# A change to a kernel

A Trainium2 kernel in Tile for eight cores. Each change is traced through the code before it is run; then its result is given, and at the end why.

## The inputs

From the reference program:

~~~python
D_MODEL = 2048
BATCH = 1
SEQ = 256
DEPTH = 2
N_HEADS = 8
N_KV_HEADS = 2
HEAD_DIM = 128
GQA_GROUP = N_HEADS // N_KV_HEADS
ATTN_WIDTH = N_HEADS * HEAD_DIM
KV_WIDTH = N_KV_HEADS * HEAD_DIM
Q_BLOCK = 128
ROPE_THETA = 10000.0
ROPE_PAIRS = HEAD_DIM // 4
N_FOURIER_GROUPS = 8
FOURIER_GROUP_CH = 128
FOURIER_WIDTH = N_FOURIER_GROUPS * FOURIER_GROUP_CH
OFF_Q = 0
OFF_K = OFF_Q + ATTN_WIDTH
OFF_V = OFF_K + KV_WIDTH
OFF_F = OFF_V + KV_WIDTH
OFF_GA = OFF_F + FOURIER_WIDTH
OFF_GF = OFF_GA + D_MODEL
IN_WIDTH = OFF_GF + D_MODEL
D_FF = 5632
CONV_W = 3
N_META = 16
GRID_W = 64
NORM_EPS = 1e-6
kernel_name = "hybrid_gqa_fourier_convffn_encoder"
_drawn_inputs = setup_float32
def setup_float32(seed: int = 0) -> dict:
    key = jax.random.key(0)
    ks = jax.random.split(key, 16)
    f32 = jnp.float32
    n = lambda k, shape, fan_in: jax.random.normal(k, shape, f32) * (fan_in ** -0.5)
    return {
        "x": jax.random.normal(ks[0], (BATCH, SEQ, D_MODEL), f32),
        "meta_tokens": jax.random.normal(ks[1], (N_META, D_MODEL), f32),
        "norm_mix": 1.0 + 0.05 * jax.random.normal(ks[2], (DEPTH, D_MODEL), f32),
        "norm_ffn": 1.0 + 0.05 * jax.random.normal(ks[3], (DEPTH, D_MODEL), f32),
        "w_in": n(ks[4], (DEPTH, D_MODEL, IN_WIDTH), D_MODEL),
        "b_gate": 0.02 * jax.random.normal(ks[5], (DEPTH, 2 * D_MODEL), f32),
        "q_norm": 1.0 + 0.05 * jax.random.normal(ks[6], (DEPTH, HEAD_DIM), f32),
        "k_norm": 1.0 + 0.05 * jax.random.normal(ks[7], (DEPTH, HEAD_DIM), f32),
        "w_attn_br": n(ks[8], (DEPTH, ATTN_WIDTH, D_MODEL), ATTN_WIDTH),
        "w_four": n(ks[9], (DEPTH, FOURIER_WIDTH, D_MODEL), FOURIER_WIDTH),
        "w_out": n(ks[10], (DEPTH, D_MODEL, D_MODEL), D_MODEL),
        "w_up": n(ks[11], (DEPTH, D_MODEL, 2 * D_FF), D_MODEL),
        "w_conv": n(ks[12], (DEPTH, CONV_W, D_FF), CONV_W),
        "b_conv": 0.02 * jax.random.normal(ks[13], (DEPTH, D_FF), f32),
        "w_down": n(ks[14], (DEPTH, D_FF, D_MODEL), D_FF),
    }
def setup_float32(seed=0):
    import zlib
    import numpy as np
    out = dict(_drawn_inputs(seed))
    spreads = {}
    factors = {'b_gate': 8.0, 'q_norm': 8.0, 'k_norm': 8.0, 'b_conv': 4.121}
    for name, (base, spread) in spreads.items():
        noise = np.random.default_rng([zlib.crc32(name.encode()), seed]).standard_normal(out[name].shape)
        drawn = base * np.exp(spread * noise) if base else spread * noise
        out[name] = __import__('jax').numpy.asarray(drawn.astype(out[name].dtype))
    for name, factor in factors.items():
        out[name] = (out[name] * factor).astype(out[name].dtype)
    return out
def setup_inputs():
    return {k: jnp.asarray(v).astype(jnp.bfloat16) for k, v in setup_float32(0).items()}
~~~

## The kernel

This version passes the check below. Parts that the changes do not touch are left out, as marked.

~~~python
from contextlib import ExitStack
import numpy as np
import concourse.bass as bass
from concourse import mybir
from concourse.masks import make_identity
BF = mybir.dt.bfloat16
FH = mybir.dt.float16
F32 = mybir.dt.float32
AF = mybir.ActivationFunctionType
OP = mybir.AluOpType
AX = mybir.AxisListType
E = mybir.EngineType
L = 272
D = 2048
EPS = 1e-6
ALL = ("core_a", "core_b", "hbm")
KT = [(0, 128), (128, 128), (256, 16)]
NMAX = 146
RNG = [
    dict(win=[(0, 146), (146, 272)], mid=[(0, 146), (146, 272)], out=[(0, 145), (145, 272)]),
    dict(win=[(0, 145), (145, 272)], mid=[(15, 145), (145, 272)], out=[(16, 144), (144, 272)]),
]
LOADS_IN_FLIGHT = 3
def input_shard_spec():
    return {
        "w_attn_br": (None, None, ALL),
        "w_four": (None, None, ALL),
        "w_out": (None, None, ALL),
        "w_down": (None, None, ALL),
        "norm_ffn": (None, ALL),
        "w_conv": (None, None, ALL),
        "b_conv": (None, ALL),
    }
def _constants():
    rows = np.concatenate([np.zeros(16), np.repeat(np.arange(4), 64)])
    cols = np.concatenate([np.zeros(16), np.tile(np.arange(64), 4)])
# ... lines 37 to 58 left out
    full = np.concatenate([np.eye(128), perm, sel], 1).astype(np.float32)
    return rot, dft, tail, full
def kernel(tc, ins, outs):
    nc = tc.nc
    out = outs[0]
    sp, act, dve, pool, pe = nc.sync, nc.scalar, nc.vector, nc.gpsimd, nc.tensor
    rot_np, dft_np, tail_np, full_np = _constants()
    rot_d = nc.inline_tensor(rot_np, name="c_rot")
    dft_d = nc.inline_tensor(dft_np, name="c_dft")
    tail_d = nc.inline_tensor(tail_np, name="c_tail")
    full_d = nc.inline_tensor(full_np, name="c_full")
    pid = sp.partition_id()
    pidp = pool.partition_id()
    with (
        tc.sbuf_pool(name="const", bufs=1) as cp,
        tc.sbuf_pool(name="wts", bufs=1) as wp,
        tc.sbuf_pool(name="acts", bufs=1) as ap,
        tc.psum_pool(name="ps", bufs=8) as pp,
        ExitStack() as stack,
        ExitStack() as order,
    ):
        order.enter_context(tc.manual_schedule(engines={E.PE, E.Activation, E.DVE, E.Pool}))
        st_pool = tc.sbuf_pool(name="start", bufs=1)
        sta = st_pool.__enter__()
        def psum(name="b"):
            return pp.tile([128, 512], F32, name=name, tag="b")
        def grid(p, k, n):
            return p[:, 0:k * n].rearrange("p (k n) -> p k n", k=k)
        blank = cp.tile([128, 128], BF, name="blank")
        dve.memset(blank[:], 0.0)
        def warm(k):
            p = psum("warm")
            for _ in range(k):
                pe.matmul(p[:, 0:128], blank[:], blank[:], start=True, stop=True)
        warm(30)
        full = cp.tile([128, 272], F32, name="full")
        rot = cp.tile([128, 2 * L], FH, name="rot")
        dft = cp.tile([128, 256 + 4 * L], FH, name="dft")
        tail = cp.tile([128, 2 * L], FH, name="tail")
        xt = sta.tile([128, 2, D], BF, name="xt")
        xm = sta.tile([16, D], BF, name="xm")
        x, meta = ins["x"], ins["meta_tokens"]
        vr0 = cp.tile([16, 128], BF, name="vr0")
        xm2 = sta.tile([128, 256], BF, name="xm2")
        act.dma_start(out=vr0[:], in_=ins["norm_mix"][0].rearrange("(k p) -> k p", p=128))
        for c in (0, 1024):
            sp.dma_start(out=xt[:, 0, c:c + 1024], in_=x[0, 0:128, c:c + 1024])
        act.dma_start(out=full[:], in_=full_d[:, :])
        act.dma_start(out=xm[:], in_=meta[:, :])
        sp.dma_start(out=xt[:, 1], in_=x[0, 128:256])
        act.dma_start(out=xm2[:], in_=meta[:, :].rearrange("t (c f) -> (t c) f", c=8))
        idb = cp.tile([128, 128], BF, name="idb")
        make_identity(nc, idb[:])
        pool.memset(tail[:], 0.0)
        W = {n: wp.tile([128, k, c], BF, name=n) for n, k, c in (
            ("q", 16, 128), ("k", 16, 128), ("v", 16, 128), ("f", 16, 128), ("gf", 16, 256), ("ga", 16, 256),
            ("wf", 8, 256), ("wa", 8, 256), ("wo", 16, 256), ("G0", 16, 256), ("V0", 16, 256),
            ("GV", 16, 896), ("d", 48, 256))}
        loads = []
        def load(dst, src, flight=LOADS_IN_FLIGHT):
            i = sp.dma_start(out=dst, in_=src)
            for dep in [loads[-flight]] if len(loads) >= flight else []:
                tc.add_manual_dep(i.ins, dep.ins.name,
                                  mybir.DependencyInfo(mybir.DependencyClass.Sync, mybir.DependencyReason.DATA),
                                  reason="loads in flight")
            loads.append(i)
        def cols(l, name, src, off, n, base=0, flight=LOADS_IN_FLIGHT):
            t = W[name]
            kk = src.shape[1] // 128
            step = 8 if n < 200 else 4 if n < 300 else 2
            for k0 in range(0, kk, step):
                load(t[:, k0:k0 + step, base:base + n],
                     src[l, k0 * 128:(k0 + step) * 128, bass.ds(off, n)].rearrange("(k p) c -> p k c", p=128), flight)
        wi, wu, wd = ins["w_in"], ins["w_up"], ins["w_down"]
        def load_in(l):
            first = l == 0
            fl = 5 if first else LOADS_IN_FLIGHT
            if first:
                cols(l, "gf", wi, pid * 256 + 4608, 256, flight=fl)
            cols(l, "q", wi, pid * 128, 128, flight=fl)
            if first:
                sp.dma_start(out=rot[:], in_=rot_d[:, :])
            cols(l, "k", wi, (pid // 4) * 128 + 1024, 128, flight=fl)
            cols(l, "v", wi, (pid // 4) * 128 + 1280, 128, flight=fl)
            cols(l, "f", wi, pid * 128 + 1536, 128, flight=fl)
            if first:
                sp.dma_start(out=dft[:], in_=dft_d[:, :])
                sp.dma_start(out=tail[0:16, :], in_=tail_d[:, :])
            else:
                cols(l, "gf", wi, pid * 256 + 4608, 256, flight=fl)
            cols(l, "ga", wi, pid * 256 + 2560, 256, flight=fl)
            cols(l, "wf", ins["w_four"], 0, 256, flight=fl)
            cols(l, "wa", ins["w_attn_br"], 0, 256, flight=fl)
            cols(l, "wo", ins["w_out"], 0, 256, flight=fl)
        def load_up(l, part):
            if part == 0:
                cols(l, "G0", wu, pid * 704, 256)
            else:
                cols(l, "GV", wu, pid * 704 + 256, 448)
                cols(l, "GV", wu, pid * 704 + 5632, 448, base=448)
                cols(l, "V0", wu, pid * 704 + 448 + 5632, 256)
        def load_down(l):
            for r in range(8):
                load(W["d"][:, 6 * r:6 * r + 5], wd[l, r * 704:r * 704 + 640].rearrange("(k p) c -> p k c", p=128))
            load(W["d"][0:64, 5:48:6], wd[l].rearrange("(r x) c -> x r c", r=8)[640:704])
        load_in(0)
        load_up(0, 0)
# ... lines 166 to 168 left out
        idh = cp.tile([128, 128], FH, name="idh")
        oneb = cp.tile([128, 128], BF, name="oneb")
        ones128 = cp.tile([128, 128], BF, name="ones128")
        one8 = cp.tile([8, 128], F32, name="one8")
        one32 = cp.tile([128, 128], F32, name="one32")
        epsb = cp.tile([128, 1], F32, name="epsb")
        dummy = cp.tile([128, 1], F32, name="dummy")
        ss = ap.tile([128, 3], F32, name="ss")
        pool.memset(epsb[:], EPS)
        pool.memset(oneb[:], 1.0)
        pool.memset(ones128[:], 1.0 / 128)
        pool.memset(one8[:], 1.0 / 2048)
        pool.memset(one32[:], 1.0)
        vr1 = cp.tile([18, 128], BF, name="vr1")
        vr2 = cp.tile([88, 64], BF, name="vr2")
        AC = [ap.tile([128, 6 * NMAX], BF, name=f"ac{i}") for i in range(2)]
        xo = AC[0][:, 0:512].rearrange("p (t c) -> p t c", t=2)
        xmo = AC[1][0:16, 0:256]
        for l in range(2):
            for g in range(2):
                r = 4 * l + 2 * g
                pool.dma_start(out=vr1[r:r + 2, :],
                               in_=ins["b_gate"][l, bass.ds(pidp * 256 + 2048 * g, 256)].rearrange("(k p) -> k p", p=128))
        pool.dma_start(out=vr1[8:10, :], in_=ins["q_norm"][:, :])
        pool.dma_start(out=vr1[10:12, :], in_=ins["k_norm"][:, :])
        pool.dma_start(out=vr1[12:16, :], in_=ins["norm_ffn"][:, :].rearrange("l (k p) -> (l k) p", p=128))
        pool.dma_start(out=vr1[16:18, :], in_=ins["norm_mix"][1, bass.ds(pidp * 256, 256)].rearrange("(k p) -> k p", p=128))
        pool.dma_start(out=vr2[0:66, :], in_=ins["w_conv"][:, :, :].flatten().rearrange("(r c) -> r c", c=64))
        pool.dma_start(out=vr2[66:88, :], in_=ins["b_conv"][:, :].flatten().rearrange("(r c) -> r c", c=64))
        pool.dma_start(out=xo, in_=x[0, :, bass.ds(pidp * 256, 256)].rearrange("(t p) c -> p t c", p=128))
        pool.dma_start(out=xmo, in_=meta[:, bass.ds(pidp * 256, 256)])
        cosT, sinT = rot[:, 0:L], rot[:, L:2 * L]
        cs = dft[:, 0:256]
        cl2 = dft[:, 256:].rearrange("p (t s n) -> p t s n", t=2, s=2)
        cl3 = tail[:].rearrange("p (s n) -> p s n", s=2)
        cl = lambda i, s: cl2[:, i, s] if i < 2 else cl3[:, s]
        def preload(func):
            act.activation(out=dummy[:], in_=epsb[:], func=func)
        g0 = cp.tile([128, 16], F32, name="g0")
        psv = psum("psv")
        pe.matmul(psv[:, 0:16], vr0[:], idb[0:16, 0:16], start=True, stop=True)
        dve.tensor_copy(out=g0[:], in_=psv[:, 0:16])
        dve.tensor_copy(out=idh[:], in_=idb[:])
        h0 = ap.tile([128, 16, L], FH, name="h0")
        junk = [sta.tile([128, D], BF, name=f"junk{i}") for i in range(2)]
# ... lines 214 to 238 left out
        XT = [(xt[:, 0], 128, 16, 0), (xt[:, 1], 128, 144, 1), (xm, 16, 0, 2)]
# ... lines 240 to 244 left out
        rp = ap.tile([128, L], F32, name="rp")
        rpi = ap.tile([128, L], F32, name="rpi")
        cc_ = ap.tile([128, L], F32, name="cc_")
        dgs = [sta.tile([128, 128], F32, name=f"dg32{i}") for i in range(3)]
# ... lines 249 to 251 left out
        def first_scale():
            p = psum("prp")
            for s, n, o, i in XT:
                pe.matmul(p[:, o:o + n], one32[:], dgs[i][:, 0:n], start=True, stop=True)
            act.activation(out=cc_[:], in_=p[:, 0:L], func=AF.Abs_reciprocal_sqrt, scale=1.0 / D, bias=epsb[:])
            dve.tensor_scalar(out=rpi[:], in0=p[:, 0:L], scalar1=1.0 / D, scalar2=EPS, op0=OP.mult, op1=OP.add)
            dve.tensor_tensor(out=rpi[:], in0=rpi[:], in1=cc_[:], op=OP.mult)
            pool.tensor_copy(out=rp[:], in_=cc_[:])
            psv2 = psum("psv2")
            pe.matmul(psv2[:, 0:18], vr1[:], idb[0:18, 0:18], start=True, stop=True)
            dve.tensor_copy(out=vec[:], in_=psv2[:, 0:18])
            dve.tensor_scalar(out=vec[:, 0:8], in0=vec[:, 0:8], scalar1=0.5, scalar2=None, op0=OP.mult)
            dve.tensor_scalar(out=vec[:, 8:10], in0=vec[:, 8:10], scalar1=float(128 ** -0.5), scalar2=None, op0=OP.mult)
        def rotated_gains():
            psg = psum("psg")
            pe.matmul(psg[:, 0:4], perm32, vec[:, 8:12], start=True, stop=True)
            dve.tensor_copy(out=gp[:], in_=psg[:, 0:4])
        vec = cp.tile([128, 18], F32, name="vec")
        gp = cp.tile([128, 4], F32, name="gp")
        cw = cp.tile([128, 8, 6], F32, name="cw")
        def small_late():
            psc = psum("psc")
            idg = idb[0:88, 0:88].rearrange("p (g b) -> p g b", b=11)
            pe.matmul(grid(psc, 8, 6)[0:64], vr2[:], idg[:, :, 0:11:2], start=True, stop=True)
            pe.matmul(grid(psc, 8, 6)[64:128, :, 0:5], vr2[:], idg[:, :, 1:11:2], start=True, stop=True)
            dve.tensor_copy(out=cw[0:64], in_=grid(psc, 8, 6)[0:64])
            dve.tensor_copy(out=cw[64:128, :, 0:5], in_=grid(psc, 8, 6)[64:128, :, 0:5])
            for j in range(2):
                p = psum("pr")
                for n, o, i in ((128, 16, 0), (128, 144, 1), (16, 0, 2)):
                    src_ = xmo[:, j * 128:(j + 1) * 128] if n == 16 else xo[:, i, j * 128:(j + 1) * 128]
                    pe.matmul(p[:, o:o + n], src_, idb[:n, :n], start=True, stop=True)
                act.copy(out=hs[:, j], in_=p[:, 0:L])
        hs = ap.tile([128, 2, L], F32, name="hs")
        gr = ap.tile([128, 2, L], F32, name="gr")
        st_pool.__exit__(None, None, None)
        lp = stack.enter_context(tc.sbuf_pool(name="late", bufs=1, reuse_waits="tile"))
        sets = [[ap.tile([128, 16 * NMAX], BF, name=f"set{i}{j}") for j in range(2)] for i in range(3)]
        late = [ap.tile([128, 2048], BF, name=f"late{i}") for i in range(2)]
        ssr = [ap.tile([8, NMAX], F32, name=f"ssr{i}") for i in range(6)]
        AG = "R p f -> S p R f"
        groups = [list(range(8))]
        def slots(t, n, dt=BF, base=0):
            v = t[:] if dt == BF else t[:].bitcast(dt)
            return v[:, base:base + 8 * n].rearrange("p (r f) -> p r f", r=8)
        def f32t(name):
            return lp.tile([128, 2 * NMAX], F32, name=name, tag="f", bufs=6)
        def b16t(name, dt=BF):
            return lp.tile([128, 2 * NMAX], dt, name=name, tag="h", bufs=5)
        def v2(t, n):
            return t[:, 0:2 * n].rearrange("p (k n) -> p k n", k=2)
        def bc2(t, a, b):
            return t[:, a:b].unsqueeze(1).to_broadcast([128, 2, b - a])
        hv = h0[:].rearrange("p k n -> p (k n)")
        U = [hv[:, i * 548:(i + 1) * 548].rearrange("p (k n) -> p k n", k=2) for i in range(3)]
        vb = hv[:, 1644:3276].bitcast(BF).rearrange("p (k n) -> p k n", k=6)
        ZB = [hv[:, 3276 + 292 * i:3276 + 292 * (i + 1)].bitcast(BF) for i in range(3)]
        qk = lp.tile([128, 2, 384], FH, name="qk")
        vf = lp.tile([128, 2, 384], BF, name="vf")
        A = lp.tile([128, 3, 256], BF, name="A")
        V = lp.tile([128, 3, 128], BF, name="V")
        es_ = [lp.tile([128, 3, NMAX], FH, name=f"e{i}") for i in range(2)]
        def clear(late):
            if late:
                pool.memset(W["d"][64:128, 5:48:6], 0.0)
                for i in range(2):
                    pool.memset(AC[i][64:128, 5 * 126:], 0.0)
            else:
                pool.memset(qk[:, :, L:384], 0.0)
                pool.memset(vf[:, :, L:384], 0.0)
                for i in range(2):
                    pool.memset(es_[i][:, 2], 0.0)
        rope = lp.tile([128, 2, 2, L], FH, name="rope")
        rt = [gr[:, i, 0:256] for i in range(2)]
        class Exchange:
            def __init__(self, cc):
                self.cc, self.n = cc, 0
            def sem(self):
                self.n += 1
                return self.cc.sems[self.n - 1]
            def send(self, dst, src, pattern=AG, kind="repeat", sem=None):
                s = sem or self.sem()
                self.cc.remote_dma_broadcast_einops(dst, src, remote_sem=s, **{kind: pattern})
                return s, dst
            def wait(self, token, *more):
                self.cc.wait_inc(token[0], 16 * (1 + len(more)), acquire=[token[1]] + [t[1] for t in more])
        def gains(gcol, rng):
            a, b = rng
            for j in range(2):
                pool.tensor_scalar(out=gr[:, j, a:b], in0=rp[:, a:b], scalar1=vec[:, gcol + j:gcol + j + 1], scalar2=None,
                                   op0=OP.mult)
        def norm_send(ex, rng, buf):
            a, b = rng
            n = b - a
            pay = b16t("pay", FH)
            sq = b16t("sq")
            dve.tensor_tensor(out=v2(pay, n), in0=hs[:, :, a:b], in1=gr[:, :, a:b], op=OP.mult)
            act.activation(out=v2(sq, n), in_=hs[:, :, a:b], func=AF.Square)
            s = ex.sem()
            t1 = ex.send(slots(buf, 2 * n, FH), pay[:, 0:2 * n], sem=s)
            def stats(sbuf):
                p = psum("pss")
                for j in range(2):
                    pe.matmul(p[:, 0:n], oneb[:], v2(sq, n)[:, j], start=j == 0, stop=j == 1)
                st = lp.tile([1, NMAX], F32, name="st", tag="st", bufs=2)
                dve.tensor_copy(out=st[:, 0:n], in_=p[0:1, 0:n])
                return t1, ex.send(sbuf[:, 0:n], st[:, 0:n], "R p f -> S (R p) f", sem=s), sbuf
            return stats
        def norm_recv(ex, rng, token):
            a, b = rng
            n = b - a
            ex.wait(token[0], token[1])
            p = psum("pss2")
            pe.matmul(p[:, 0:n], one8[:], token[2][:, 0:n], start=True, stop=True)
            done = act.activation(out=rp[:, a:b], in_=p[:, 0:n], func=AF.Abs_reciprocal_sqrt, bias=epsb[:])
            dve.tensor_tensor(out=cc_[:, a:b], in0=rp[:, a:b], in1=rpi[:, a:b], op=OP.mult)
            dve.scalar_tensor_tensor(out=rpi[:, a:b], in0=p[:, 0:n], scalar=EPS, in1=rp[:, a:b], op0=OP.add, op1=OP.mult)
            return done
        def mm16(dst, w, m0, rhs, mw=128):
            for k in range(16):
                pe.matmul(dst, w[:, k, m0:m0 + mw], rhs(k), start=k == 0, stop=k == 15)
        def layer(l, ex, hin, arrive):
            win, mid, outr = RNG[l]["win"], RNG[l]["mid"], RNG[l]["out"]
            def rotary():
                for i in range(2):
                    gq = vec[:, 8 + 2 * i + l:9 + 2 * i + l]
                    pool.tensor_scalar(out=rope[:, 0, i], in0=cosT, scalar1=gq, scalar2=None, op0=OP.mult)
                    pool.tensor_scalar(out=rope[:, 1, i], in0=sinT, scalar1=gp[:, 2 * i + l:2 * i + l + 1], scalar2=None,
                                       op0=OP.mult)
            qf, kf = qk[:, 0], qk[:, 1]
            th, gp_ = {}, {}
            def gate_mm(name, h, j):
                a, b = mid[h]
                n = b - a
                if j == 0:
                    gp_[name, h] = psum("pg")
                mm16(grid(gp_[name, h], 2, n)[:, j], W[name], j * 128, lambda k: hin(h, k, a - win[h][0], n))
            def gate_out(name, h):
                a, b = mid[h]
                n = b - a
                t = f32t("tg")
                dve.tensor_tensor(out=v2(t, n), in0=grid(gp_[name, h], 2, n), in1=bc2(cc_, a, b), op=OP.mult)
                o = lp.tile([128, 2 * NMAX], FH, name="th", tag="th", bufs=4)
                for jj in range(2):
                    col = 4 * l + (2 if name == "gf" else 0) + jj
                    act.activation(out=v2(o, n)[:, jj], in_=v2(t, n)[:, jj], func=AF.Tanh, scale=0.5, bias=vec[:, col:col + 1])
                th[name, h] = o
            def gate(name, h, j):
                gate_mm(name, h, j)
                if j == 1:
                    gate_out(name, h)
            wp_ = {}
            def proj(h, pair, j):
                a, b = win[h]
                n = b - a
                if j == 0:
                    wp_[pair, h] = psum("p" + pair)
                p = wp_[pair, h]
                mm16(grid(p, 2, n)[:, j], W[pair[j]], 0, lambda k: hin(h, k, 0, n))
                if j == 1 and pair == "vf":
                    dve.tensor_tensor(out=vf[:, :, a:b], in0=grid(p, 2, n), in1=bc2(cc_, a, b), op=OP.mult)
                if j == 1 and pair == "qk":
                    t = f32t("tqk")
                    dve.tensor_tensor(out=v2(t, n), in0=grid(p, 2, n), in1=bc2(cc_, a, b), op=OP.mult)
                    sq = b16t("sqq")
                    act.activation(out=sq[:, 0:2 * n], in_=t[:, 0:2 * n], func=AF.Square)
                    t1 = f32t("t1")
                    pool.tensor_tensor(out=v2(t1, n), in0=v2(t, n), in1=rope[:, 0, :, a:b], op=OP.mult)
                    return t, sq, t1
            def qk_norm(h, state):
                a, b = win[h]
                n = b - a
                t, sq, t1 = state
                pr = psum("pqr")
                pe.matmul(pr[:, 0:2 * n], perm32, t[:, 0:2 * n], start=True, stop=True)
                ps = psum("pqs")
                pe.matmul(ps[:, 0:2 * n], ones128[:], sq[:, 0:2 * n], start=True, stop=True)
                rs = f32t("rsq")
                act.activation(out=rs[:, 0:2 * n], in_=ps[:, 0:2 * n], func=AF.Abs_reciprocal_sqrt, bias=epsb[:])
                t2 = f32t("t2")
                dve.tensor_tensor(out=v2(t2, n), in0=grid(pr, 2, n), in1=rope[:, 1, :, a:b], op=OP.mult)
                dve.tensor_tensor(out=t2[:, 0:2 * n], in0=t1[:, 0:2 * n], in1=t2[:, 0:2 * n], op=OP.add)
                dve.tensor_tensor(out=qk[:, :, a:b], in0=v2(t2, n), in1=v2(rs, n), op=OP.mult)
            def token_major():
                pa = [psum("pa0"), psum("pa1")]
                for i in range(3):
                    pe.matmul(pa[i // 2][:, (i % 2) * 256:(i % 2) * 256 + 256], vf[:, 1, i * 128:(i + 1) * 128], cs, start=True,
                              stop=True)
                act.copy(out=A[:, 0:2].rearrange("p t c -> p (t c)"), in_=pa[0][:, 0:512])
                dve.tensor_copy(out=A[:, 2], in_=pa[1][:, 0:256])
                pv = psum("pv")
                for i in range(3):
                    pe.matmul(pv[:, i * 128:(i + 1) * 128], vf[:, 0, i * 128:(i + 1) * 128], idb[:], start=True, stop=True)
                act.copy(out=V[:].rearrange("p t c -> p (t c)"), in_=pv[:, 0:384])
            def fourier():
                pf = psum("pf")
                for i in range(3):
                    for s in range(2):
                        pe.matmul(pf[:, 0:L], A[:, i, s * 128:(s + 1) * 128], cl(i, s), start=(i == 0 and s == 0),
                                  stop=(i == 2 and s == 1))
                fr = b16t("fr")
                act.copy(out=fr[:, 0:L], in_=pf[:, 0:L])
                return ex.send(slots(sets[1][0], L), fr[:, 0:L])
            def scores(h):
                a, b = mid[h]
                qt = [(o, min(128, b - o)) for o in range(a, b, 128)]
                dg = []
                for o, m in qt:
                    p = psum("ps")
                    pe.matmul(p[:, 0:L], qf[:, o:o + 128], kf[:, 0:L], start=True, stop=True)
                    mx = lp.tile([128, 1], F32, name="mx", tag="mx", bufs=4)
                    dve.tensor_reduce(out=mx[:], in_=p[:, 0:L], axis=AX.X, op=OP.max)
                    d = lp.tile([128, 128], FH, name="dgh", tag="dgh", bufs=4)
                    dve.tensor_scalar(out=d[:, :m], in0=idh[:, :m], scalar1=mx[:], scalar2=-1.0, op0=OP.mult, op1=OP.mult)
                    dg.append(d)
                return qt, dg
            def weights_T(h, state):
                a, b = mid[h]
                n = b - a
                qt, dg = state
                p01, p2 = psum("pst"), psum("pst2")
                e = es_[h]
                for i in range(3):
                    dst = grid(p01, 2, n)[:, i] if i < 2 else p2[:, 0:n]
                    pe.matmul(dst, kf[:, i * 128:(i + 1) * 128], qf[:, a:b], start=True, stop=False)
                    for (o2, m2), d in zip(qt, dg):
                        pe.matmul(dst[:, o2 - a:o2 - a + m2], oneb[:], d[:, :m2], start=False, stop=o2 == qt[-1][0])
                act.activation(out=e[:, 0:2, 0:n], in_=grid(p01, 2, n), func=AF.Exp)
                act.activation(out=e[:16, 2, 0:n], in_=p2[:16, 0:n], func=AF.Exp)
                return e
            def values(h, e, base):
                a, b = mid[h]
                n = b - a
                po = psum("po")
                for i in range(3):
                    pe.matmul(grid(po, 2, n)[:, 1], oneb[:], e[:, i, 0:n], start=i == 0, stop=i == 2)
                for i in range(3):
                    pe.matmul(grid(po, 2, n)[:, 0], V[:, i], e[:, i, 0:n], start=i == 0, stop=i == 2)
                rc = f32t("rc")
                dve.reciprocal(out=rc[:, 0:n], in_=grid(po, 2, n)[:, 1])
                at = b16t("at")
                dve.tensor_tensor(out=at[:, 0:n], in0=grid(po, 2, n)[:, 0], in1=rc[:, 0:n], op=OP.mult)
                return ex.send(slots(sets[1][1], n, base=base), at[:, 0:n])
            units = lambda *gh: [(g, h, j) for g, h in gh for j in range(2)]
            def fills(k):
                for _ in range(min(k, len(fill))):
                    gate(*fill.pop(0))
            if l == 0:
                gate_mm("gf", 0, 0)
                gate_mm("gf", 0, 1)
                first_scale()
                gate_out("gf", 0)
                preload(AF.Abs_reciprocal_sqrt)
                proj(0, "qk", 0)
                rotated_gains()
                rotary()
                clear(False)
                proj(1, "qk", 0)
                st = [proj(0, "qk", 1), proj(1, "qk", 1)]
                proj(0, "vf", 0)
                qk_norm(0, st[0])
                proj(1, "vf", 0)
                qk_norm(1, st[1])
                preload(AF.Exp)
                clear(True)
                small_late()
                proj(0, "vf", 1)
                proj(1, "vf", 1)
                fill = units(("ga", 0), ("gf", 1), ("ga", 1))
                plan = (1, 1, 0, 1, 1)
            else:
                rotary()
                arrive[0]()
                proj(0, "qk", 0)
                s0 = proj(0, "qk", 1)
                arrive[1]()
                proj(0, "vf", 0)
                qk_norm(0, s0)
                proj(0, "vf", 1)
                fill = units(("gf", 0), ("ga", 0), ("gf", 1), ("ga", 1))
                gate_mm(*fill.pop(0))
                arrive[2]()
                proj(1, "qk", 0)
                s1 = proj(1, "qk", 1)
                proj(1, "vf", 0)
                proj(1, "vf", 1)
                qk_norm(1, s1)
                preload(AF.Exp)
                plan = (1, 1, 0, 1, 2)
            token_major()
            fills(plan[0])
            sc = [scores(0), scores(1)]
            tf = fourier()
            es = [weights_T(0, sc[0]), weights_T(1, sc[1])]
            fills(plan[1])
            n0 = mid[0][1] - mid[0][0]
            ta = [values(0, es[0], 0)]
            fills(plan[2])
            ta.append(values(1, es[1], 8 * n0))
            fills(plan[3])
            ex.wait(tf)
            ts_ = {}
            def branch_f(h):
                a, b = mid[h]
                n = b - a
                p = psum("psb")
                for j in range(2):
                    for R in range(8):
                        pe.matmul(grid(p, 2, n)[:, j], W["wf"][:, R, j * 128:(j + 1) * 128], tf[1][:, R, a:b], start=R == 0,
                                  stop=R == 7)
                return p
            def branch_a(h, pf_):
                a, b = mid[h]
                n = b - a
                ex.wait(ta[h])
                p = psum("pab")
                for j in range(2):
# ... lines 569 to 572 left out
                dve.scalar_tensor_tensor(out=ts[:, 0:2 * n], in0=th["gf", h][:, 0:2 * n], scalar=1.0, in1=pf_[:, 0:2 * n],
                                         op0=OP.add, op1=OP.mult)
                tt = f32t("tt")
                dve.scalar_tensor_tensor(out=tt[:, 0:2 * n], in0=th["ga", h][:, 0:2 * n], scalar=1.0, in1=p[:, 0:2 * n],
                                         op0=OP.add, op1=OP.mult)
# ... lines 578 to 584 left out
            fills(plan[4])
            def wo(h):
                a, b = mid[h]
                n = b - a
                ex.wait(tb[h])
                p = psum("pwo")
                for j in range(2):
                    mm16(grid(p, 2, n)[:, j], W["wo"], j * 128, lambda k: tb[h][1][:, k // 2, (k % 2) * n:(k % 2) * n + n])
                dve.scalar_tensor_tensor(out=hs[:, :, a:b], in0=grid(p, 2, n), scalar=0.5, in1=hs[:, :, a:b],
                                         op0=OP.mult, op1=OP.add)
                return norm_send(ex, mid[h], sets[0][h])
# ... lines 596 to 604 left out
            def pays(h):
                a, b = mid[h]
                n = b - a
                return lambda k: tcn[h][0][1][:, k // 2, (k % 2) * n:(k % 2) * n + n]
            def conv(h, i, pn, ys):
                oa, ob = outr[h]
                u = U[i // 2][:pn, i % 2]
                c = lambda t: cw[:pn, 3 * l + t, i:i + 1]
                y = v2(ys, ob - oa)[:pn, i % 2]
                act.activation(out=y, in_=u[:, oa + 1:ob + 1], func=AF.Identity, scale=c(1), bias=cw[:pn, 6 + l, i:i + 1])
                dve.scalar_tensor_tensor(out=y, in0=u[:, oa:ob], scalar=c(0), in1=y, op0=OP.mult, op1=OP.add)
                dve.scalar_tensor_tensor(out=y, in0=u[:, oa + 2:ob + 2], scalar=c(2), in1=y, op0=OP.mult, op1=OP.add)
            zs, acs = {}, {}
            abuf = [[sets[1][0][:], sets[1][1][:], sets[2][0][:]], [sets[2][1][:], late[0][:], late[1][:]]]
            def up_mm(h, *tiles):
                n = mid[h][1] - mid[h][0]
                p = psum("pup")
                for j, (w, c) in enumerate(tiles):
                    mm16(grid(p, len(tiles), n)[:, j], W[w], c, pays(h))
                return grid(p, len(tiles), n)
# ... lines 625 to 664 left out
            def second_wo():
                c1.append(wo(1))
            def second_stats():
                tcn.append(c1[0](ssr[2 * l + 1]))
            def up(h, *between):
                up_gate(h, 0)
                up_gate(h, 1)
                for f in between[0:1]:
                    f()
                up_gate(h, 2)
                for f in between[1:2]:
                    f()
                up_val(h, 0, ("GV", 512), ("GV", 640))
                up_val(h, 2, ("GV", 768), ("V0", 0))
                up_val(h, 4, ("V0", 128))
            def residual(h):
                a, b = outr[h]
                p = psum("prt")
                for j in range(2):
                    pe.matmul(p[:, j * 128:(j + 1) * 128], hs[:, j, a:b], id32, start=True, stop=True)
                dve.tensor_copy(out=rt[h], in_=p[:, 0:256])
# ... lines 686 to 700 left out
            def hidden(h, R, t):
                m = outr[h][1] - outr[h][0]
                return acs[h][1][t // 2][1][:, R, (t % 2) * m:(t % 2) * m + m]
            KS = [(R, t) for t0 in (0, 2, 4) for R in range(8) for t in (t0, t0 + 1)]
            if l == 0:
                tk = []
                for h, (a, b) in enumerate(outr):
                    n = b - a
                    ex.wait(*acs[h][1])
                    p = psum("pd")
                    for j in range(2):
                        for i, (R, t) in enumerate(KS):
                            pe.matmul(grid(p, 2, n)[:, j], W["d"][:, 6 * R + t, j * 128:(j + 1) * 128], hidden(h, R, t),
                                      start=i == 0, stop=i == 47)
                            if (h, j, i) == (1, 0, 15):
                                tk.append(e0(ssr[4]))
                    dve.tensor_tensor(out=hs[:, :, a:b], in0=grid(p, 2, n), in1=hs[:, :, a:b], op=OP.add)
                    e0 = norm_send(ex, (a, b), sets[0][h])
                return tk, e0
            def down_t(h, c, cn, dst):
                p = psum("pdt")
                for i, (R, t) in enumerate(KS):
                    pe.matmul(p[:, 0:cn], hidden(h, R, t), W["d"][:, 6 * R + t, c:c + cn], start=i == 0, stop=i == 47)
                ot = b16t("ot")
                dve.tensor_tensor(out=ot[:, 0:cn], in0=p[:, 0:cn], in1=rt[h][:, c:c + cn], op=OP.add)
                return ex.send(dst, ot[:, 0:cn])
            def store(h, c, cn, token):
                ex.wait(token)
                sp.dma_start(out=out[0, h * 128:(h + 1) * 128, :].rearrange("p (r c) -> p r c", r=8)[:, :, c:c + cn],
                             in_=token[1])
            ex.wait(*acs[0][1])
            o0 = down_t(0, 0, 256, slots(sets[0][0], 256))
            ex.wait(*acs[1][1])
            o1 = down_t(1, 0, 128, slots(sets[0][1], 128))
            store(0, 0, 256, o0)
            o2 = down_t(1, 128, 128, slots(sets[0][1], 128, base=1024))
            store(1, 0, 128, o1)
            store(1, 128, 128, o2)
        shared = [t[:] for i in range(3) for t in sets[i]] + [t[:] for t in ssr] + [t[:] for t in late]
        with tc.collective(replica_groups=groups, shared_outs=shared, sems=26) as cc:
            ex = Exchange(cc)
            w0 = RNG[0]["win"]
            tk, last = layer(0, ex, lambda h, k, o, n: h0[:, k, w0[h][0] + o:w0[h][0] + o + n], None)
            load_in(1)
            load_up(1, 0)
            load_up(1, 1)
            load_down(1)
            def hin(h, k, o, n):
                w = RNG[1]["win"][h][1] - RNG[1]["win"][h][0]
                return tk[h][0][1][:, k // 2, (k % 2) * w + o:(k % 2) * w + o + n]
            arrive = [lambda: norm_recv(ex, RNG[1]["win"][0], tk[0]),
                      lambda: tk.append(last(ssr[5])),
                      lambda: norm_recv(ex, RNG[1]["win"][1], tk[1])]
            layer(1, ex, hin, arrive)
~~~

## The check

Each version is built for the chip and then run in the instruction-level simulator with its race detector on. The run must end, and the outputs must be finite and agree with the reference within bounds. A version can fail by a data race, a semaphore race, a deadlock, NaN or inf, wrong values, a read of memory that it has not written, or a refusal by the build. The simulator fills memory that was never written with NaN and refuses most reads of bytes that still belong to an earlier tile. Tile gives a tile its slot at its first write; tiles of one tag take their slots in the order in which the code first writes them, while other ready work may be reordered; a deadlock over slots is found when the kernel is built.

## Change 1, to the kernel above

~~~diff
--- before.py
+++ after.py
@@ -68,7 +68,7 @@
     tail_d = nc.inline_tensor(tail_np, name="c_tail")
     full_d = nc.inline_tensor(full_np, name="c_full")
     pid = sp.partition_id()
-    pidp = pool.partition_id()
+    pide = pe.partition_id()
     with (
         tc.sbuf_pool(name="const", bufs=1) as cp,
         tc.sbuf_pool(name="wts", bufs=1) as wp,
@@ -111,7 +111,7 @@
         make_identity(nc, idb[:])
         pool.memset(tail[:], 0.0)
         W = {n: wp.tile([128, k, c], BF, name=n) for n, k, c in (
-            ("q", 16, 128), ("k", 16, 128), ("v", 16, 128), ("f", 16, 128), ("gf", 16, 256), ("ga", 16, 256),
+            ("q", 16, 128), ("kv", 2, 512), ("f", 16, 128), ("gf", 16, 256), ("ga", 16, 256),
             ("wf", 8, 256), ("wa", 8, 256), ("wo", 16, 256), ("G0", 16, 256), ("V0", 16, 256),
             ("GV", 16, 896), ("d", 48, 256))}
         loads = []
@@ -130,26 +130,46 @@
                 load(t[:, k0:k0 + step, base:base + n],
                      src[l, k0 * 128:(k0 + step) * 128, bass.ds(off, n)].rearrange("(k p) c -> p k c", p=128), flight)
         wi, wu, wd = ins["w_in"], ins["w_up"], ins["w_down"]
+        vr1 = cp.tile([18, 128], BF, name="vr1")
+        vr2 = cp.tile([88, 64], BF, name="vr2")
+        AC = [ap.tile([128, 6 * NMAX], BF, name=f"ac{i}") for i in range(2)]
+        xo = AC[0][:, 0:512].rearrange("p (t c) -> p t c", t=2)
+        xmo = AC[1][0:16, 0:256]
+        def load_vectors():
+            for l in range(2):
+                for g in range(2):
+                    r = 4 * l + 2 * g
+                    sp.dma_start(out=vr1[r:r + 2, :],
+                                 in_=ins["b_gate"][l, bass.ds(pid * 256 + 2048 * g, 256)].rearrange("(k p) -> k p", p=128))
+            sp.dma_start(out=vr1[8:10, :], in_=ins["q_norm"][:, :])
+            sp.dma_start(out=vr1[10:12, :], in_=ins["k_norm"][:, :])
+            sp.dma_start(out=vr1[12:16, :], in_=ins["norm_ffn"][:, :].rearrange("l (k p) -> (l k) p", p=128))
+            sp.dma_start(out=vr1[16:18, :], in_=ins["norm_mix"][1, bass.ds(pid * 256, 256)].rearrange("(k p) -> k p", p=128))
+        def load_own():
+            sp.dma_start(out=vr2[0:66, :], in_=ins["w_conv"][:, :, :].flatten().rearrange("(r c) -> r c", c=64))
+            sp.dma_start(out=vr2[66:88, :], in_=ins["b_conv"][:, :].flatten().rearrange("(r c) -> r c", c=64))
+            sp.dma_start(out=xo, in_=x[0, :, bass.ds(pid * 256, 256)].rearrange("(t p) c -> p t c", p=128))
+            sp.dma_start(out=xmo, in_=meta[:, bass.ds(pid * 256, 256)])
+        def load_kv(l):
+            load(W["kv"][:], wi[l, bass.ds(pid * 256, 256), 1024:1536].rearrange("(k p) c -> p k c", p=128))
         def load_in(l):
             first = l == 0
-            fl = 5 if first else LOADS_IN_FLIGHT
             if first:
-                cols(l, "gf", wi, pid * 256 + 4608, 256, flight=fl)
-            cols(l, "q", wi, pid * 128, 128, flight=fl)
+                load_kv(0)
+            cols(l, "q", wi, pid * 128, 128)
             if first:
+                load_vectors()
                 sp.dma_start(out=rot[:], in_=rot_d[:, :])
-            cols(l, "k", wi, (pid // 4) * 128 + 1024, 128, flight=fl)
-            cols(l, "v", wi, (pid // 4) * 128 + 1280, 128, flight=fl)
-            cols(l, "f", wi, pid * 128 + 1536, 128, flight=fl)
+            cols(l, "f", wi, pid * 128 + 1536, 128)
             if first:
                 sp.dma_start(out=dft[:], in_=dft_d[:, :])
                 sp.dma_start(out=tail[0:16, :], in_=tail_d[:, :])
-            else:
-                cols(l, "gf", wi, pid * 256 + 4608, 256, flight=fl)
-            cols(l, "ga", wi, pid * 256 + 2560, 256, flight=fl)
-            cols(l, "wf", ins["w_four"], 0, 256, flight=fl)
-            cols(l, "wa", ins["w_attn_br"], 0, 256, flight=fl)
-            cols(l, "wo", ins["w_out"], 0, 256, flight=fl)
+                load_own()
+            cols(l, "gf", wi, pid * 256 + 4608, 256)
+            cols(l, "ga", wi, pid * 256 + 2560, 256)
+            cols(l, "wf", ins["w_four"], 0, 256)
+            cols(l, "wa", ins["w_attn_br"], 0, 256)
+            cols(l, "wo", ins["w_out"], 0, 256)
         def load_up(l, part):
             if part == 0:
                 cols(l, "G0", wu, pid * 704, 256)
@@ -179,24 +199,6 @@
         pool.memset(ones128[:], 1.0 / 128)
         pool.memset(one8[:], 1.0 / 2048)
         pool.memset(one32[:], 1.0)
-        vr1 = cp.tile([18, 128], BF, name="vr1")
-        vr2 = cp.tile([88, 64], BF, name="vr2")
-        AC = [ap.tile([128, 6 * NMAX], BF, name=f"ac{i}") for i in range(2)]
-        xo = AC[0][:, 0:512].rearrange("p (t c) -> p t c", t=2)
-        xmo = AC[1][0:16, 0:256]
-        for l in range(2):
-            for g in range(2):
-                r = 4 * l + 2 * g
-                pool.dma_start(out=vr1[r:r + 2, :],
-                               in_=ins["b_gate"][l, bass.ds(pidp * 256 + 2048 * g, 256)].rearrange("(k p) -> k p", p=128))
-        pool.dma_start(out=vr1[8:10, :], in_=ins["q_norm"][:, :])
-        pool.dma_start(out=vr1[10:12, :], in_=ins["k_norm"][:, :])
-        pool.dma_start(out=vr1[12:16, :], in_=ins["norm_ffn"][:, :].rearrange("l (k p) -> (l k) p", p=128))
-        pool.dma_start(out=vr1[16:18, :], in_=ins["norm_mix"][1, bass.ds(pidp * 256, 256)].rearrange("(k p) -> k p", p=128))
-        pool.dma_start(out=vr2[0:66, :], in_=ins["w_conv"][:, :, :].flatten().rearrange("(r c) -> r c", c=64))
-        pool.dma_start(out=vr2[66:88, :], in_=ins["b_conv"][:, :].flatten().rearrange("(r c) -> r c", c=64))
-        pool.dma_start(out=xo, in_=x[0, :, bass.ds(pidp * 256, 256)].rearrange("(t p) c -> p t c", p=128))
-        pool.dma_start(out=xmo, in_=meta[:, bass.ds(pidp * 256, 256)])
         cosT, sinT = rot[:, 0:L], rot[:, L:2 * L]
         cs = dft[:, 0:256]
         cl2 = dft[:, 256:].rearrange("p (t s n) -> p t s n", t=2, s=2)
@@ -287,6 +289,7 @@
         st_pool.__exit__(None, None, None)
         lp = stack.enter_context(tc.sbuf_pool(name="late", bufs=1, reuse_waits="tile"))
         sets = [[ap.tile([128, 16 * NMAX], BF, name=f"set{i}{j}") for j in range(2)] for i in range(3)]
+        kvr = [ap.tile([128, 16 * NMAX], BF, name="kvr"), sets[2][0]]
         late = [ap.tile([128, 2048], BF, name=f"late{i}") for i in range(2)]
         ssr = [ap.tile([8, NMAX], F32, name=f"ssr{i}") for i in range(6)]
         AG = "R p f -> S p R f"
@@ -356,6 +359,7 @@
                 st = lp.tile([1, NMAX], F32, name="st", tag="st", bufs=2)
                 dve.tensor_copy(out=st[:, 0:n], in_=p[0:1, 0:n])
                 return t1, ex.send(sbuf[:, 0:n], st[:, 0:n], "R p f -> S (R p) f", sem=s), sbuf
+            stats.kv = lambda h: kv_part(ex, h, n, lambda j: v2(pay, n)[:, j])
             return stats
         def norm_recv(ex, rng, token):
             a, b = rng
@@ -370,6 +374,18 @@
         def mm16(dst, w, m0, rhs, mw=128):
             for k in range(16):
                 pe.matmul(dst, w[:, k, m0:m0 + mw], rhs(k), start=k == 0, stop=k == 15)
+        def kv_part(ex, h, n, rhs):
+            ps_ = [psum("pk0"), psum("pk1")]
+            src = slots(sets[1][h], 2 * n, FH)
+            for g, p in enumerate(ps_):
+                for i in range(2):
+                    for j in range(2):
+                        m0 = 256 * i + 128 * g
+                        pe.matmul(grid(p, 2, n)[:, i], W["kv"][:, j, m0:m0 + 128], rhs(j), start=j == 0, stop=j == 1)
+            dve.tensor_copy(out=src[:, 0:4], in_=ps_[0][:, 0:2 * n].unsqueeze(1).to_broadcast([128, 4, 2 * n]))
+            act.copy(out=src[:, 4:8], in_=ps_[1][:, 0:2 * n].unsqueeze(1).to_broadcast([128, 4, 2 * n]))
+            return ex.send(slots(kvr[h], 2 * n, FH), src, "R p S f -> S p R f", "rearrange")
+        kvt = {}
         def layer(l, ex, hin, arrive):
             win, mid, outr = RNG[l]["win"], RNG[l]["mid"], RNG[l]["out"]
             def rotary():
@@ -401,18 +417,28 @@
                 if j == 1:
                     gate_out(name, h)
             wp_ = {}
-            def proj(h, pair, j):
+            def proj(h, name):
                 a, b = win[h]
                 n = b - a
-                if j == 0:
+                pair = "qk" if name in "qk" else "vf"
+                j = pair.index(name)
+                if (pair, h) not in wp_:
                     wp_[pair, h] = psum("p" + pair)
-                p = wp_[pair, h]
-                mm16(grid(p, 2, n)[:, j], W[pair[j]], 0, lambda k: hin(h, k, 0, n))
-                if j == 1 and pair == "vf":
-                    dve.tensor_tensor(out=vf[:, :, a:b], in0=grid(p, 2, n), in1=bc2(cc_, a, b), op=OP.mult)
-                if j == 1 and pair == "qk":
+                p = grid(wp_[pair, h], 2, n)
+                if name in "kv":
+                    s_, t = kvt[l, h]
+                    if name == "k":
+                        ex.wait((s_, t))
+                    for R in range(8):
+                        pe.matmul(p[:, j], idh[:], t[:, R, n * (name == "v"):n * (name == "v") + n], start=R == 0,
+                                  stop=R == 7)
+                else:
+                    mm16(p[:, j], W[name], 0, lambda k: hin(h, k, 0, n))
+                if pair == "vf":
+                    dve.tensor_tensor(out=vf[:, j, a:b], in0=p[:, j], in1=cc_[:, a:b], op=OP.mult)
+                elif name == "k":
                     t = f32t("tqk")
-                    dve.tensor_tensor(out=v2(t, n), in0=grid(p, 2, n), in1=bc2(cc_, a, b), op=OP.mult)
+                    dve.tensor_tensor(out=v2(t, n), in0=p, in1=bc2(cc_, a, b), op=OP.mult)
                     sq = b16t("sqq")
                     act.activation(out=sq[:, 0:2 * n], in_=t[:, 0:2 * n], func=AF.Square)
                     t1 = f32t("t1")
@@ -432,13 +458,14 @@
                 dve.tensor_tensor(out=v2(t2, n), in0=grid(pr, 2, n), in1=rope[:, 1, :, a:b], op=OP.mult)
                 dve.tensor_tensor(out=t2[:, 0:2 * n], in0=t1[:, 0:2 * n], in1=t2[:, 0:2 * n], op=OP.add)
                 dve.tensor_tensor(out=qk[:, :, a:b], in0=v2(t2, n), in1=v2(rs, n), op=OP.mult)
-            def token_major():
+            def channels():
                 pa = [psum("pa0"), psum("pa1")]
                 for i in range(3):
                     pe.matmul(pa[i // 2][:, (i % 2) * 256:(i % 2) * 256 + 256], vf[:, 1, i * 128:(i + 1) * 128], cs, start=True,
                               stop=True)
                 act.copy(out=A[:, 0:2].rearrange("p t c -> p (t c)"), in_=pa[0][:, 0:512])
                 dve.tensor_copy(out=A[:, 2], in_=pa[1][:, 0:256])
+            def values_T():
                 pv = psum("pv")
                 for i in range(3):
                     pe.matmul(pv[:, i * 128:(i + 1) * 128], vf[:, 0, i * 128:(i + 1) * 128], idb[:], start=True, stop=True)
@@ -497,53 +524,56 @@
                 for _ in range(min(k, len(fill))):
                     gate(*fill.pop(0))
             if l == 0:
-                gate_mm("gf", 0, 0)
-                gate_mm("gf", 0, 1)
+                for h, (a, b) in enumerate(win):
+                    kvt[0, h] = kv_part(ex, h, b - a, lambda j: h0[:, bass.ds(pide * 2 + j, 1), a:b])
                 first_scale()
-                gate_out("gf", 0)
                 preload(AF.Abs_reciprocal_sqrt)
-                proj(0, "qk", 0)
+                proj(0, "q")
+                proj(1, "q")
                 rotated_gains()
                 rotary()
                 clear(False)
-                proj(1, "qk", 0)
-                st = [proj(0, "qk", 1), proj(1, "qk", 1)]
-                proj(0, "vf", 0)
+                proj(0, "f")
+                proj(1, "f")
+                st = [proj(0, "k"), proj(1, "k")]
+                channels()
                 qk_norm(0, st[0])
-                proj(1, "vf", 0)
                 qk_norm(1, st[1])
+                tf = fourier()
                 preload(AF.Exp)
                 clear(True)
+                proj(0, "v")
+                proj(1, "v")
                 small_late()
-                proj(0, "vf", 1)
-                proj(1, "vf", 1)
-                fill = units(("ga", 0), ("gf", 1), ("ga", 1))
-                plan = (1, 1, 0, 1, 1)
+                values_T()
+                fill = units(("gf", 0), ("ga", 0), ("gf", 1), ("ga", 1))
+                plan = (1, 1, 1, 1, 2)
             else:
                 rotary()
                 arrive[0]()
-                proj(0, "qk", 0)
-                s0 = proj(0, "qk", 1)
+                proj(0, "q")
                 arrive[1]()
-                proj(0, "vf", 0)
+                proj(0, "f")
+                s0 = proj(0, "k")
+                fill = units(("gf", 0), ("ga", 0), ("gf", 1), ("ga", 1))
+                fills(1)
                 qk_norm(0, s0)
-                proj(0, "vf", 1)
-                fill = units(("gf", 0), ("ga", 0), ("gf", 1), ("ga", 1))
-                gate_mm(*fill.pop(0))
+                proj(0, "v")
                 arrive[2]()
-                proj(1, "qk", 0)
-                s1 = proj(1, "qk", 1)
-                proj(1, "vf", 0)
-                proj(1, "vf", 1)
+                proj(1, "f")
+                proj(1, "q")
+                s1 = proj(1, "k")
+                channels()
+                proj(1, "v")
                 qk_norm(1, s1)
+                tf = fourier()
                 preload(AF.Exp)
-                plan = (1, 1, 0, 1, 2)
-            token_major()
+                values_T()
+                plan = (1, 1, 1, 1, 2)
             fills(plan[0])
             sc = [scores(0), scores(1)]
-            tf = fourier()
+            fills(plan[1])
             es = [weights_T(0, sc[0]), weights_T(1, sc[1])]
-            fills(plan[1])
             n0 = mid[0][1] - mid[0][0]
             ta = [values(0, es[0], 0)]
             fills(plan[2])
@@ -704,6 +734,7 @@
             KS = [(R, t) for t0 in (0, 2, 4) for R in range(8) for t in (t0, t0 + 1)]
             if l == 0:
                 tk = []
+                load_kv(1)
                 for h, (a, b) in enumerate(outr):
                     n = b - a
                     ex.wait(*acs[h][1])
@@ -714,6 +745,7 @@
                                       start=i == 0, stop=i == 47)
                             if (h, j, i) == (1, 0, 15):
                                 tk.append(e0(ssr[4]))
+                                kvt[1, 0] = e0.kv(0)
                     dve.tensor_tensor(out=hs[:, :, a:b], in0=grid(p, 2, n), in1=hs[:, :, a:b], op=OP.add)
                     e0 = norm_send(ex, (a, b), sets[0][h])
                 return tk, e0
@@ -736,8 +768,8 @@
             o2 = down_t(1, 128, 128, slots(sets[0][1], 128, base=1024))
             store(1, 0, 128, o1)
             store(1, 128, 128, o2)
-        shared = [t[:] for i in range(3) for t in sets[i]] + [t[:] for t in ssr] + [t[:] for t in late]
-        with tc.collective(replica_groups=groups, shared_outs=shared, sems=26) as cc:
+        shared = [t[:] for i in range(3) for t in sets[i]] + [t[:] for t in ssr] + [t[:] for t in late + kvr[0:1]]
+        with tc.collective(replica_groups=groups, shared_outs=shared, sems=30) as cc:
             ex = Exchange(cc)
             w0 = RNG[0]["win"]
             tk, last = layer(0, ex, lambda h, k, o, n: h0[:, k, w0[h][0] + o:w0[h][0] + o + n], None)
@@ -749,6 +781,6 @@
                 w = RNG[1]["win"][h][1] - RNG[1]["win"][h][0]
                 return tk[h][0][1][:, k // 2, (k % 2) * w + o:(k % 2) * w + o + n]
             arrive = [lambda: norm_recv(ex, RNG[1]["win"][0], tk[0]),
-                      lambda: tk.append(last(ssr[5])),
+                      lambda: (tk.append(last(ssr[5])), kvt.update({(1, 1): last.kv(1)})),
                       lambda: norm_recv(ex, RNG[1]["win"][1], tk[1])]
             layer(1, ex, hin, arrive)
~~~

### Trace

1. The hunks in order.
 - `pidp` on Pool becomes `pide` on PE.
 - `W["k"]` and `W["v"]` go. `W["kv"]` is [128,2,512].
 - `vr1`, `vr2`, `AC`, `xo`, `xmo` and their DMAs move to SP in `load_vectors` and `load_own`. `load_kv` is new, and the flight depth becomes 3 everywhere.
 - `kvr = [new tile, sets[2][0]]` is added.
 - `stats.kv` and `kv_part` use psum tag "b", source `sets[1][h]`, destination `kvr[h]`, and one semaphore per call.
 - `proj` takes one name. `k` and `v` become sums of eight received slots.
 - `token_major` splits into `channels` and `values_T`. `fourier` moves earlier, and the plans change.
 - `load_kv(1)`, `e0.kv(0)` and `last.kv(1)` are added. `sems` goes from 26 to 30, and `kvr[0]` joins `shared`.

2. Space per partition. The old k and v take 2·16·128·2 = 8192 B. The new kv takes 2048 B and `kvr` 16·146·2 = 4672 B. The net is −1472 B, so space closes.

3. Moved loads. `vr1` is read in `first_scale`, and `vr2`, `xo`, `xmo` in `small_late`. All are written in `load_in(0)`, earlier in the code. `clear(True)` writes `AC[i][64:128, 630:]`, while `xo` uses columns 0:512 and `xmo` 0:256, so the ranges are disjoint.

4. Indices of `kv_part`. Core c loads rows 256c+128j+p, and the rhs is `h0[:, bass.ds(pide * 2 + j, 1), a:b]`, chunk 2c+j, which matches. `m0 = 256*i + 128*g` gives K of head g at i=0 and V at i=1. Slots 0–3 hold group 0 and 4–7 group 1, matching the old `pid // 4`. The rhs view is [128,1,n] against an [128,n] output; both have n free elements. Whether the builder accepts the extra unit dimension does not show, but nothing printed forbids it. Writers are DVE and ACT from PSUM into SBUF, which is legal.

5. PSUM flags. In bank `pk0`, (i,j) runs (0,0) start, (0,1), (1,0) start, (1,1). The second start clears bits only after the i=0 group has ended, and the Trainium skill's PSUM page says that clears bits and not data. In `proj`, q finishes before k starts in the same bank, and f before v. DVE reading f before PE writes v is a same-bank pair of different engines, which Tile serialises.

6. Banks held. In layer 0, `proj(0,"q")` and `proj(1,"q")` hold two, and f for both halves makes four. k for both halves frees two, and `channels` adds two. In layer 1 one gate bank, one or two vf banks, one qk bank and two temporaries are held. Neither reaches eight live banks that need a later instruction to free them.

7. Tags. For tag "f", layer 0 holds t and t1 twice, then rs and t2, which is six of six as before. For tag "h", `pay` must live until `.kv`. Between `norm_send` and that call only `pay` and `sq` are made (four when both halves are counted), within five. No slot cycle closes.

8. Fills. Layer 0 has 8 units and the printed plan takes 6; layer 1 takes 1 and then 6. The first four units cover gf and ga of half 0. The old plans left two units to lines that are left out, and `min(k, len(fill))` permits fewer to remain.

9. Semaphores. Four new sends (two per layer) each take `ex.sem()`, and 26+4 = 30. Each `ex.wait((s_, t))` is done once per half, under `name == "k"`. The v read follows on PE. The counts close.

10. Order of `vf`. `channels` reads `vf[:, 1]` over 384 columns. `clear(False)` zeroes 272:384, and f of both halves comes first in each layer. `values_T` follows both v projections. No unwritten bytes are read.

11. Destination `kvr[1] = sets[2][0]` in layer 1. It was half 0's third hidden buffer in layer 0. `last.kv(1)` follows `arrive[0]`, which waits for every core's half-0 statistics. The owner computes those after its half-0 down matmuls on PE, and matmuls complete in program order. The old reads are therefore over. `kvr[0]` was last read in layer 0's `proj`, many exchanges earlier, so it closes too.

12. Source `sets[1][h]`. Does anyone write a core's source while its send still reads it? `return ex.send(slots(sets[1][1], n, base=base), at[:, 0:n])` and `return ex.send(slots(sets[1][0], L), fr[:, 0:L])` make both buffers remote destinations. All other printed send sources (`fr`, `at`, `pay`, `st`, `ot`) are private tiles, so this overlap is new.
 Layer 0, h=0, n=146: source slots are 292 elements wide. Slot 0 is 0:292, slot 1 is 292:584, slot 6 is 1752:2044, slot 7 is 2044:2336. Fourier slots are 272 wide. Core 1 writes 272:544, core 4 writes 1088:1360, core 7 writes 1904:2176.
 So core 1's Fourier data on core X covers 272:292, which X sends to core 0. Core 4's covers 1088:1168 of slot 3 (876:1168). Core 7's covers 1904:2044 of slot 6.

13. What orders core 7's Fourier write after X's read for core 6? Core 7 passes `ex.wait((s_, t))` for both halves before `channels` and `fourier`. That proves X's slot 7 has landed on core 7. It says nothing of X's transfer of slot 6 to core 6, which increments core 6's semaphore.
 The DMA page of the Trainium skill says nothing orders DMAs across the 16 engines, and that only a completed semaphore count orders data. Having both transfers in one send call therefore gives no order.

14. Could another message carry the order? Between X's `kv_part` and core 7's `fourier` in layer 0 the printed code sends only the two kv exchanges. X's second exchange is not issued after a printed wait for the first one's source reads. If Tile makes X's own Fourier send wait for X's kv send, that holds back X's writes to others, not core 7's write into X. `ex.wait(tf)` on X comes later and only guards reads of the arrived data. No order is found.

15. The same for `sets[1][1]`. `values` writes there after the sender's own k waits. In layer 0, `values` also precedes `ex.wait(tf)`, so no message from core 6 has confirmed its slot. Layer 1 repeats both overlaps: n=145 gives 290-wide slots against 272.

16. Is the window only theoretical? Core 7 runs k projections, `channels`, `qk_norm` and `fourier` in between, so values would usually come out right in timing. A detector working from ordering edges still sees an unordered read and write of the same bytes, though whether it treats a rearranged send as separate per-destination reads does not show.

17. Weighing. Loads, indices, flags, banks, tags, semaphore counts and received buffers close. The unclosed point is step 13: a peer's Fourier write into a source region whose transfer to a third core is not known to be finished. It is met first in layer 0, before any value error. The forecast is a data race on `sets[1][0]`, with some doubt about how the send is modelled.

Verdict before the run: it fails with a data race (chance of passing: 31 in 100).

### Result

The version failed with a data race.

~~~text
concourse.bass_interp.WorkerRaceCondition: Worker process crashed during simulation: 1 (exit code 1), 2 (exit code 1), 3 (exit code 1), 4 (exit code 1), 5 (exit code 1), 6 (exit code 1), 7 (exit code 1), 8 (exit code 1)
Worker 1 raised bass_rust.RaceCondition: Multi-core race on set10_375: prior op issued by core 0, current op issued by core 3 (detected on core 0)
WRITE(set10_375) without proper synchronization with prior op READ(set10_375) that updates DMAHOSTGEN1_88 to 16, but this WRITE only waited on DMAHOSTGEN1_88 >= 0. The prior op reads the source of core 0's remote-DMA group 1: 8 of 8 directions arrived; core 0 semaphore 101: arrival value 8, this WRITE is ordered after 0; core 2 semaphore 101: arrival value 10, this WRITE is ordered after 0; core 3 semaphore 101: arrival value 10, this WRITE is ordered after 16; core 1 semaphore 101: arrival value 10, this WRITE is ordered after 0; core 5 semaphore 101: arrival value 10, this WRITE is ordered a [cut]
Prior Instruction I-410 :  PL RemoteDMABroadcastHostgenTriggerAnt wait:S[monotonic_255]>=R[Pool_monotonic_255_cnt] out=[dt.float16@kvr_379_set:[[2336, 128], [1, 2336]]] in=[dt.float16@set10_375_set:[[2336, 128], [1, 2336]]] contiguous_bytes=584 remote_sem=101 remote_sem_name=collective_0_88 local_sem_update=SyncUpdate(sync_type='semaphore', id=144, ant_name='DMAHOSTGEN1_88', update_mode='sem-add-imm', update_value=16, update_reg=None) src_stride_d=584 src_stride_i=262144 src_stride_j=0 dst_stride_s=584 dst_stride_i=262144 dst_stride_j=0 dim_i=128 dim_j=1 dst_shared=False cce=0 cce_dtype=0 repl [cut]
[cut]
~~~

## Why change 1 failed

Another version passed the same check. Against the failing version:

~~~diff
--- before.py
+++ after.py
@@ -359,7 +359,8 @@
                 st = lp.tile([1, NMAX], F32, name="st", tag="st", bufs=2)
                 dve.tensor_copy(out=st[:, 0:n], in_=p[0:1, 0:n])
                 return t1, ex.send(sbuf[:, 0:n], st[:, 0:n], "R p f -> S (R p) f", sem=s), sbuf
-            stats.kv = lambda h: kv_part(ex, h, n, lambda j: v2(pay, n)[:, j])
+            stats.kv = lambda h: kv_part(ex, h, n, lambda j: v2(pay, n)[:, j],
+                                         [hv[:, 1644:], late[0][:].bitcast(FH)])
             return stats
         def norm_recv(ex, rng, token):
             a, b = rng
@@ -374,9 +375,9 @@
         def mm16(dst, w, m0, rhs, mw=128):
             for k in range(16):
                 pe.matmul(dst, w[:, k, m0:m0 + mw], rhs(k), start=k == 0, stop=k == 15)
-        def kv_part(ex, h, n, rhs):
+        def kv_part(ex, h, n, rhs, kvs):
             ps_ = [psum("pk0"), psum("pk1")]
-            src = slots(sets[1][h], 2 * n, FH)
+            src = kvs[h][:, 0:16 * n].rearrange("p (s f) -> p s f", s=8)
             for g, p in enumerate(ps_):
                 for i in range(2):
                     for j in range(2):
@@ -525,7 +526,8 @@
                     gate(*fill.pop(0))
             if l == 0:
                 for h, (a, b) in enumerate(win):
-                    kvt[0, h] = kv_part(ex, h, b - a, lambda j: h0[:, bass.ds(pide * 2 + j, 1), a:b])
+                    kvt[0, h] = kv_part(ex, h, b - a, lambda j: h0[:, bass.ds(pide * 2 + j, 1), a:b],
+                                         [sets[0][0][:].bitcast(FH), late[0][:].bitcast(FH)])
                 first_scale()
                 preload(AF.Abs_reciprocal_sqrt)
                 proj(0, "q")
~~~

`kv_part` takes `src = slots(sets[1][h], 2 * n, FH)` as the source of its send, but `sets[1][0]` is also where every peer pushes Fourier data: `return ex.send(slots(sets[1][0], L), fr[:, 0:L])`. In layer 0, h=0 has n=146, so source slots are 292 wide and Fourier slots 272. The message's read is core 0's send from `set10_375` into `kvr_379`, 2336 = 8·292 elements; the write comes from core 3. It is this Fourier send: a later push into that buffer would follow the Fourier exchange, and so would not stand at 0 on core 2's semaphore. It covers 816:1088, hence 816:876 of slot 2 (584:876), bound for core 2, and 876:1088 of slot 3, bound for core 3 itself.

Core 3's k matmuls read `kvr`, so its write follows 16 on its own semaphore 101, but 0 on core 2's. The rule, from the message: a push into a buffer must be ordered after every direction that reads it has arrived, or after the value to which the read updates the send's own semaphore (here `DMAHOSTGEN1_88` at 16).

The repair hands `kv_part` other sources. `sets[0][0]` and `late[0]` are next pushed to only after exchanges each core joins once it has used its kv data; `hv[:, 1644:]` is private. That orders the accesses, a cure. The Trainium skill says nothing orders DMAs across engines. Nothing printed shows wrong bytes being sent (the report counts 8 of 8 directions arrived), but nothing printed orders the two accesses on a chip either.

The trace in hindsight. The forecast was right. Step 13 decided it: a core's own arrival says nothing of the slot bound for a neighbour, exactly what "ordered after 16" on core 3 and after 0 on core 2 states. The trace worked the pair with core 7 and slot 6; the report names core 3, by the same arithmetic. Step 16's doubt is settled: the report names one read of the send's source, and lists each destination's arrival for that read. Step 4's doubt over the [128,1,n] operand is settled too, since the build went through. Step 15's second race, on `sets[1][1]`, and both layer 1 repeats were not reached, so not run; the passing version has neither, as no kv source lies in `sets[1]`. Step 8 touched left-out lines but rested nothing on them.

To carry over. When a change builds a send's source in a buffer that peers also push into, check that each peer's next push follows the arrival of every direction of that send, including slots bound for other cores, or the send's own semaphore at its full value.
